# Key L2 normalisation in the delta-rule groups: row sums and a logarithm/exponential root on the Scalar engine, with the stage schedule shifted to match

A Trainium2 kernel in raw Bass, reviewed for correctness before it was run.

## The reference

~~~python
import jax, jax.numpy as jnp
from jax import lax
import numpy as np
D_MODEL = 2048
BATCH = 1
SEQ = 256
DEPTH = 1
PLE_DIM = 256
EPS = 1e-6
GM_CHUNK = 128
GM_GROUP_DIM = 128
GM_GROUPS = D_MODEL // 256
GM_WIDTH = GM_GROUPS * GM_GROUP_DIM
DN_HEAD_DIM = 128
DN_HEADS = D_MODEL // DN_HEAD_DIM
DN_WIDTH = DN_HEADS * DN_HEAD_DIM
DN_CONV = 4
DN_CHUNK = 64
D_FF = ((-(-(8 * D_MODEL) // 3) + 255) // 256) * 256
IN_SIZES = (2 * GM_WIDTH, 3 * DN_WIDTH, DN_WIDTH, DN_HEADS, DN_HEADS, 2 * D_MODEL)
IN_WIDTH = sum(IN_SIZES)
IN_SPLIT_POINTS = tuple(int(c) for c in np.cumsum(IN_SIZES)[:-1])
kernel_name = "hybrid_gmlp_gated_deltanet_block"
def rms_norm(x, gain):
    xf = x.astype(jnp.float32)
    xf = xf * lax.rsqrt(jnp.mean(xf * xf, axis=-1, keepdims=True) + EPS)
    return (xf * gain.astype(jnp.float32)).astype(x.dtype)
def l2norm(x):
    return x * lax.rsqrt(jnp.sum(x * x, axis=-1, keepdims=True) + EPS)
def chunked_spatial_gating(uv, v_gain, w_s, b_s):
    b, s, _ = uv.shape
    u, v = jnp.split(uv, 2, axis=-1)
    v = rms_norm(v, v_gain)
    v = v.reshape(b, s // GM_CHUNK, GM_CHUNK, GM_GROUPS, GM_GROUP_DIM)
    causal = jnp.tril(jnp.ones((GM_CHUNK, GM_CHUNK), dtype=bool))
    w = jnp.where(causal[None], w_s, 0.0)
    sv = jnp.einsum('gts,bnsgc->bntgc', w, v) + jnp.transpose(b_s)[None, None, :, :, None]
    return u * sv.reshape(b, s, GM_WIDTH)
def causal_short_conv(x, w):
    c = x.shape[-1]
    y = lax.conv_general_dilated(
        x, w[:, None, :].astype(x.dtype), window_strides=(1,),
        padding=((DN_CONV - 1, 0),), dimension_numbers=('NWC', 'WIO', 'NWC'),
        feature_group_count=c)
    return jax.nn.silu(y)
def gated_delta_rule(q, k, v, g, beta):
    out_dtype = v.dtype
    f32 = jnp.float32
    b, s, h, dk = q.shape
    dv = v.shape[-1]
    n = s // DN_CHUNK
    q = l2norm(q.astype(f32)) * (dk ** -0.5)
    k = l2norm(k.astype(f32))
    v = v.astype(f32)
    def chunks(t):
        t = t.reshape((b, n, DN_CHUNK, h) + t.shape[3:])
        return jnp.moveaxis(t, 3, 1)
    q, k, v = chunks(q), chunks(k), chunks(v)
    g = jnp.cumsum(chunks(g.astype(f32)), axis=-1)
    beta = chunks(beta.astype(f32))
    tril = jnp.tril(jnp.ones((DN_CHUNK, DN_CHUNK), dtype=bool))
    strict = jnp.tril(jnp.ones((DN_CHUNK, DN_CHUNK), dtype=bool), -1)
    diff = g[..., :, None] - g[..., None, :]
    decay = jnp.where(tril, jnp.exp(jnp.where(tril, diff, 0.0)), 0.0)
    k_beta = k * beta[..., None]
    m = jnp.where(strict, jnp.einsum('bhnid,bhnjd->bhnij', k_beta, k) * decay, 0.0)
    rhs = jnp.concatenate([v * beta[..., None], k_beta * jnp.exp(g)[..., None]], axis=-1)
    sol = lax.linalg.triangular_solve(m, rhs, left_side=True, lower=True, unit_diagonal=True)
    u_c, w_c = sol[..., :dv], sol[..., dv:]
    qk = jnp.einsum('bhnid,bhnjd->bhnij', q, k) * decay
    g_last = g[..., -1]
    q_dec = q * jnp.exp(g)[..., None]
    k_tail = k * jnp.exp(g_last[..., None] - g)[..., None]
    def step(state, xs):
        qk_i, u_i, w_i, qd_i, kt_i, gl_i = xs
        v_new = u_i - jnp.einsum('bhcd,bhde->bhce', w_i, state)
        o = jnp.einsum('bhcd,bhde->bhce', qd_i, state) + jnp.einsum('bhij,bhje->bhie', qk_i, v_new)
        state = state * jnp.exp(gl_i)[..., None, None] + jnp.einsum('bhcd,bhce->bhde', kt_i, v_new)
        return state, o
    xs = tuple(jnp.moveaxis(t, 2, 0) for t in (qk, u_c, w_c, q_dec, k_tail, g_last))
    state0 = jnp.zeros((b, h, dk, dv), f32)
    _, o = lax.scan(step, state0, xs)
    o = jnp.transpose(o, (1, 0, 3, 2, 4)).reshape(b, s, h, dv)
    return o.astype(out_dtype)
def setup_inputs(seed: int = 0) -> dict:
    key = jax.random.key(seed)
    ks = jax.random.split(key, 24)
    f32 = jnp.float32
    def normal(k, shape, scale):
        return jax.random.normal(k, shape, f32) * scale
    def gain(k, shape):
        return 1.0 + 0.02 * jax.random.normal(k, shape, f32)
    L = DEPTH
    x = jax.random.normal(ks[0], (BATCH, SEQ, D_MODEL), f32)
    p = jax.random.normal(ks[1], (DEPTH, BATCH, SEQ, PLE_DIM), f32)
    norm_mix = gain(ks[2], (L, D_MODEL))
    w_in = normal(ks[3], (L, D_MODEL, IN_WIDTH), D_MODEL ** -0.5)
    gm_v_norm = gain(ks[4], (L, GM_WIDTH))
    gm_w_s = normal(ks[5], (L, GM_GROUPS, GM_CHUNK, GM_CHUNK), GM_CHUNK ** -0.5)
    gm_b_s = 1.0 + 0.1 * jax.random.normal(ks[6], (L, GM_GROUPS, GM_CHUNK), f32)
    dn_conv_w = normal(ks[7], (L, DN_CONV, 3 * DN_WIDTH), DN_CONV ** -0.5)
    dn_a_log = jnp.log(jax.random.uniform(ks[8], (L, DN_HEADS), f32, 1.0, 16.0))
    dt = jnp.exp(jax.random.uniform(ks[9], (L, DN_HEADS), f32, np.log(1e-3), np.log(1e-1)))
    dn_dt_bias = dt + jnp.log(-jnp.expm1(-dt))
    dn_out_norm = gain(ks[10], (L, DN_HEAD_DIM))
    w_branch_a = normal(ks[11], (L, GM_WIDTH, D_MODEL), GM_WIDTH ** -0.5)
    w_branch_b = normal(ks[12], (L, DN_WIDTH, D_MODEL), DN_WIDTH ** -0.5)
    w_out = normal(ks[13], (L, D_MODEL, D_MODEL), D_MODEL ** -0.5)
    norm_ffn = gain(ks[14], (L, D_MODEL))
    w_gate_up = normal(ks[15], (L, D_MODEL, 2 * D_FF), D_MODEL ** -0.5)
    w_down = normal(ks[16], (L, D_FF, D_MODEL), D_FF ** -0.5)
    ple_norm = gain(ks[17], (L, D_MODEL))
    w_ple_gate = normal(ks[18], (L, D_MODEL, D_MODEL), D_MODEL ** -0.5)
    w_ple_proj = normal(ks[19], (L, PLE_DIM, D_MODEL), PLE_DIM ** -0.5)
    norm_final = gain(ks[20], (D_MODEL,))
    return {"x": x, "p": p, "norm_mix": norm_mix, "w_in": w_in, "gm_v_norm": gm_v_norm,
            "gm_w_s": gm_w_s, "gm_b_s": gm_b_s, "dn_conv_w": dn_conv_w, "dn_a_log": dn_a_log,
            "dn_dt_bias": dn_dt_bias, "dn_out_norm": dn_out_norm, "w_branch_a": w_branch_a,
            "w_branch_b": w_branch_b, "w_out": w_out, "norm_ffn": norm_ffn, "w_gate_up": w_gate_up,
            "w_down": w_down, "ple_norm": ple_norm, "w_ple_gate": w_ple_gate,
            "w_ple_proj": w_ple_proj, "norm_final": norm_final}
def reference(x, p, norm_mix, w_in, gm_v_norm, gm_w_s, gm_b_s, dn_conv_w, dn_a_log, dn_dt_bias,
              dn_out_norm, w_branch_a, w_branch_b, w_out, norm_ffn, w_gate_up, w_down,
              ple_norm, w_ple_gate, w_ple_proj, norm_final):
    b, s, _ = x.shape
    for i in range(DEPTH):
        h = rms_norm(x, norm_mix[i])
        proj = h @ w_in[i]
        gm_uv, dn_qkv, dn_z, dn_beta, dn_a, gate_logits = jnp.split(proj, IN_SPLIT_POINTS, axis=-1)
        y_a = chunked_spatial_gating(jax.nn.gelu(gm_uv, approximate=False), gm_v_norm[i], gm_w_s[i], gm_b_s[i])
        qkv = causal_short_conv(dn_qkv, dn_conv_w[i])
        q, k, v = jnp.split(qkv, 3, axis=-1)
        q = q.reshape(b, s, DN_HEADS, DN_HEAD_DIM)
        k = k.reshape(b, s, DN_HEADS, DN_HEAD_DIM)
        v = v.reshape(b, s, DN_HEADS, DN_HEAD_DIM)
        beta = jax.nn.sigmoid(dn_beta)
        g = -jnp.exp(dn_a_log[i].astype(jnp.float32)) * jax.nn.softplus(
            dn_a.astype(jnp.float32) + dn_dt_bias[i].astype(jnp.float32))
        o = gated_delta_rule(q, k, v, g, beta)
        o = rms_norm(o, dn_out_norm[i]) * jax.nn.silu(dn_z.reshape(b, s, DN_HEADS, DN_HEAD_DIM))
        y_b = o.reshape(b, s, DN_WIDTH)
        gate_a, gate_b = jnp.split(jax.nn.sigmoid(gate_logits), 2, axis=-1)
        merged = gate_a * (y_a @ w_branch_a[i]) + gate_b * (y_b @ w_branch_b[i])
        x = x + merged @ w_out[i]
        h = rms_norm(x, norm_ffn[i])
        f_gate, f_up = jnp.split(h @ w_gate_up[i], 2, axis=-1)
        x = x + (jax.nn.silu(f_gate) * f_up) @ w_down[i]
        ple_gate = jax.nn.sigmoid(rms_norm(x, ple_norm[i]) @ w_ple_gate[i])
        x = x + ple_gate * (p[i] @ w_ple_proj[i])
    return rms_norm(x, norm_final)
_drawn_inputs = setup_inputs
def setup_inputs(seed=0):
    import zlib
    import numpy as np
    out = dict(_drawn_inputs(seed))
    spreads = {}
    factors = {'norm_mix': 3.931,
     'gm_v_norm': 34.712,
     'dn_out_norm': 38.169,
     'norm_ffn': 13.637,
     'ple_norm': 200.0,
     'norm_final': 23.832,
     'gm_b_s': 4.299,
     'w_ple_gate': 21.872,
     'p': 8.0,
     'w_ple_proj': 8.0}
    for name, (base, spread) in spreads.items():
        noise = np.random.default_rng([zlib.crc32(name.encode()), seed]).standard_normal(out[name].shape)
        drawn = base * np.exp(spread * noise) if base else spread * noise
        out[name] = __import__('jax').numpy.asarray(drawn.astype(out[name].dtype))
    for name, factor in factors.items():
        out[name] = (out[name] * factor).astype(out[name].dtype)
    return out
~~~

## The kernel before

This version passed the check below.

Parts that the change does not touch are left out, as marked.

~~~python
import numpy as np
import concourse.bass as bass
from concourse import mybir
F32 = mybir.dt.float32
F32R = mybir.dt.float32r
ACT = mybir.ActivationFunctionType
ALU = mybir.AluOpType
ds = bass.ds
P = 128
SEQ = 256
D = 2048
TILES = SEQ // P
KD = D // P
HEADS = 16
GROUP = 4
NGROUPS = HEADS // GROUP
GM = 1024
GMT = GM // P
FF = 5632
KF = FF // P
PLE = 256
COLS = 512
HALF_K = 2
RING = 4
LEAD = 3
EPS = 1e-6
BIG = 1e30
HID = D // P // HALF_K
HGM = GM // P // HALF_K
HFF = KF // HALF_K
NB = D // COLS
FB = FF // COLS
BLK_U, BLK_V, BLK_Q, BLK_K, BLK_DV, BLK_Z, BLK_GA, BLK_GB = 0, 2, 4, 8, 12, 16, 20, 24
C_MIX, C_FFN, C_PLE, C_FIN, C_GMV, C_DNO, C_CONV = 0, 16, 32, 48, 64, 72, 73
NCOL = C_CONV + 4 * 48
PLAN = [("qkv", 4, 3 * HID, (2, 1)), ("uv", 1, 4 * HID, (2, 2)), ("z", 2, 2 * HID, (1, 1)),
# ... lines 37 to 44 left out
TOTAL = _h
# ... lines 46 to 50 left out
def build(nc, win, wba, wa, wb, wo, wgu, wd, wpg, wpp, xT_d, pT_d, cols_d, hv_d, gmw_d, gmb_d, out_d):
    scratch_m = nc.dram_tensor("inv_in", (8, 4, 32, 32), F32, kind="Internal").ap()
    scratch_x = nc.dram_tensor("inv_out", (8, 4, 8, 4, 32), F32, kind="Internal").ap()
    cursor = [(nc.sbuf_base + 63) // 64 * 64]
    def at(name, shape, dt, offset=None):
        size = int(np.prod(shape[1:])) * 4
        if offset is None:
# ... lines 58 to 60 left out
    def sem(name):
        return nc.alloc_semaphore(name)
# ... lines 63 to 116 left out
    flo = shared("flo", [P, KF, SEQ], F32R, 44)
    pw = shared("pw", [P, KD, SEQ], F32, 0)
    cols = at("cols", [P, NCOL], F32)
    ones = at("ones", [P, P], F32)
    R = at("R", [P, SEQ], F32)
    Rt = at("Rt", [P, SEQ], F32)
    hv = at("hv", [48, 3], F32)
    tok = at("tok", [P, 5, TILES, HEADS], F32)
    selg = at("selg", [48, GROUP], F32)
    length = at("length", [P, 3, 8], F32)
    rcol = at("rcol", [P, TILES], F32)
    vsum = at("vsum", [P, 2, TILES], F32)
    vrms = at("vrms", [P, TILES], F32)
    sqsum = at("sqsum", [P, 2, SEQ], F32)
    t = [at(f"t{n}", [P, GROUP, SEQ], F32) for n in range(3)]
    pre_at = cursor[0]
    pre = at("pre", [P, GROUP, SEQ + 4], F32)
    phi = at("phi", [P, PLE // P, SEQ], F32R, offset=pre_at)
    plo = at("plo", [P, PLE // P, SEQ], F32R, offset=pre_at + 2048)
    acc = [nc.alloc_psum_tensor(f"acc{n}", [P, 2, COLS], F32) for n in range(2)]
    ps = [nc.alloc_psum_tensor(f"ps{n}", [P, 2, COLS], F32) for n in range(2)]
    psf = [x[:].rearrange("p a n -> p (a n)") for x in ps]
    def heads(flat, width):
        return flat.rearrange("p (h n) -> p h n", n=width)
    accv = [heads(a[:].rearrange("p a n -> p (a n)"), SEQ) for a in acc]
    psv = [heads(x, SEQ) for x in psf]
    psq = [heads(x, P) for x in psf]
    raw_in = [sem(f"raw_in{n}") for n in range(RING)]
    hi_done, lo_done, half_used = sem("hi_done"), sem("lo_done"), sem("half_used")
    acc_read = [sem(f"acc_read{n}") for n in range(2)]
    cols_in, x_in, ba_in, gm_in = sem("cols_in"), [sem(f"x_in{n}") for n in range(4)], sem("ba_in"), sem("gm_in")
    pool_step, waits_carried = sem("pool_step"), sem("waits_carried")
    consts_made, wba_scaled = sem("consts_made"), sem("wba_scaled")
    sq_added, sq_summed, mean_inv, r_done = sem("sq_added"), sem("sq_summed"), sem("mean_inv"), sem("r_done")
    x0_gain, x0_sq, x0_hi, x0_lo = sem("x0_gain"), sem("x0_sq"), sem("x0_hi"), sem("x0_lo")
    ba_out, rcol_out, rcol_done = sem("ba_out"), sem("rcol_out"), sem("rcol_done")
    ba_dve, ba_act, tok_T, tok_done = sem("ba_dve"), sem("ba_act"), sem("tok_T"), sem("tok_done")
    tok_eg = sem("tok_eg")
    pre_done, conv_mac, conv_done, conv_silu = sem("pre_done"), sem("conv_mac"), sem("conv_done"), sem("conv_silu")
    convv_silu = sem("convv_silu")
    qk_sq, sel_done, g_out = sem("qk_sq"), sem("sel_done"), sem("g_out")
    qk_len, qk_mean, k_inv, k_rooted, k_diag_done, k_rows_out = (sem("qk_len"), sem("qk_mean"), sem("k_inv"), sem("k_rooted"),
                                                                 sem("k_diag_done"), sem("k_rows_out"))
    k_normed, diff_done, decay_done, qdec_done = sem("k_normed"), sem("diff_done"), sem("decay_done"), sem("qdec_done")
    gram_m_out, gram_q_out, negm_done, qkT_done = sem("gram_m_out"), sem("gram_q_out"), sem("negm_done"), sem("qkT_done")
    kT_out, vT_out, k_scaled, v_scaled = sem("kT_out"), sem("vT_out"), sem("k_scaled"), sem("v_scaled")
    m_stored, m_in, x_inv, x_stored, invT_placed, inv_zero = (sem("m_stored"), sem("m_in"), sem("x_inv"), sem("x_stored"),
                                                           sem("invT_placed"), sem("inv_zero"))
    g_copied, exp_done = sem("g_copied"), sem("exp_done")
    merge_out, merge_act, merge_dve = sem("merge_out"), sem("merge_act"), sem("merge_dve")
    delta_out, delta_act, delta_dve = sem("delta_out"), sem("delta_act"), sem("delta_dve")
    o_len, o_mean, o_root, o_diag, o_rows, ps_free = (sem("o_len"), sem("o_mean"), sem("o_root"), sem("o_diag"), sem("o_rows"),
                                                      sem("ps_free"))
    o_gained, diagT_in, eye_made, diag_turned = sem("o_gained"), sem("diagT_in"), sem("eye_made"), sem("diag_turned")
    gm_masked, v_gelu, v_mean, v_root, v_normed = sem("gm_masked"), sem("v_gelu"), sem("v_mean"), sem("v_root"), sem("v_normed")
# ... lines 172 to 237 left out
    with nc.Block() as block:
# ... lines 239 to 293 left out
        def _(pool):
# ... lines 295 to 297 left out
                pool.wait_ge(pool_step, value)
            g.memset(ones[:], 1.0).then_inc(consts_made, 1)
            chain(g.memset(ident[:], 0.0), 1)
            g.affine_select(out=ident[:], in_=ident[:], compare_op=ALU.not_equal, fill=1.0, base=0,
                            pattern=[[-1, P]], channel_multiplier=1).then_inc(consts_made, 1)
            chain(g.memset(mask_m[:], 0.0), 2)
            g.affine_select(out=mask_m[:], in_=mask_m[:], compare_op=ALU.is_gt, fill=BIG, base=0,
                            pattern=[[-1, P]], channel_multiplier=1).then_inc(consts_made, 1)
            chain(g.memset(mask_q[:], 0.0), 3)
            g.affine_select(out=mask_q[:], in_=mask_q[:], compare_op=ALU.is_ge, fill=-BIG, base=0,
                            pattern=[[1, P]], channel_multiplier=-1).then_inc(consts_made, 1)
            g.memset(bg[:], 0.0).then_inc(consts_made, 1)
            g.memset(pre[:, :, 0:4], 0.0).then_inc(consts_made, 1)
            chain(g.memset(sqsum[:], 0.0), 4)
            g.memset(inv[:], 0.0)
            g.memset(invT[:], 0.0).then_inc(inv_zero, 1)
            g.memset(blk_eye[:], 0.0).then_inc(eye_made, 1)
            pool.wait_ge(eye_made, 1)
            for q in range(4):
                g.memset(blk_eye[32 * q:32 * q + 32].rearrange("p i c -> p (i c)")[:, 8 * q:256:33], 1.0).then_inc(eye_made, 1)
                pool.wait_ge(eye_made, q + 2)
            for q in range(8):
                pool.wait_ge(x0_sq, q + 1)
                g.tensor_tensor(sqsum[:], sqsum[:], piece(t[1], q % 2), ALU.add).then_inc(sq_added, 1)
                pool.wait_ge(sq_added, q + 1)
            pool.wait_ge(cols_in, 16)
            pool.wait_ge(ba_in, 32)
            g.tensor_tensor(wba_sb[:], wba_sb[:], bc(cols[:, C_MIX:C_MIX + KD], 48), ALU.mult).then_inc(wba_scaled, 1)
            INV_STEPS = 63
            def invert(d, v):
                chain(g.tensor_copy(blk_x[:], blk_eye[:]), v + 1)
                pool.wait_ge(m_in, 64 * (d + 1))
                for j in range(31):
                    r, c = 31 - j, j // 4 + 1
                    tmp = blk_t[:, 0:r, 0:c]
                    chain(g.tensor_tensor(tmp, blk_m[:, j + 1:32, j:j + 1].to_broadcast([P, r, c]),
                                          blk_x[:, j:j + 1, 0:c].to_broadcast([P, r, c]), ALU.mult), v + 2 + 2 * j)
                    chain(g.tensor_tensor(blk_x[:, j + 1:32, 0:c], blk_x[:, j + 1:32, 0:c], tmp, ALU.add), v + 3 + 2 * j)
                carry_wait(pool)
                g.tensor_copy(blk_xT[:], blk_x[:].rearrange("p i c -> p c i")).then_inc(x_inv, 1)
# ... lines 338 to 356 left out
            def residual(n):
# ... lines 358 to 361 left out
                with pool.Fori(0, 2) as i:
                    for q in range(4):
                        pool.wait_ge(s["sq"], 4 * i + q + 1)
                        g.tensor_tensor(sqsum[:], sqsum[:], piece(t[1], q % 2), ALU.add).then_inc(s["added"], 1)
                        pool.wait_ge(s["added"], 4 * i + q + 2)
            residual(0)
# ... lines 368 to 374 left out
            for b in range(NB):
# ... lines 376 to 381 left out
                for j in range(2):
                    q = 2 * b + j
                    pool.wait_ge(ple_sq, q + 1)
                    if b < NB - 1:
                        g.tensor_tensor(sqsum[:], sqsum[:], piece(t[1], j), ALU.add).then_inc(sq_added, 1)
                    g.tensor_tensor(tiles(xT, b, j), tiles(xT, b, j),
                                    bc(cols[:, C_FIN + 4 * b + 2 * j:C_FIN + 4 * b + 2 * j + 2], SEQ), ALU.mult).then_inc(ple_gain, 1)
# ... lines 389 to 395 left out
        def _(pe):
            mm = nc.tensor.matmul
            def gemm(phase, i, n0, halves, buf, use, xhi, xlo, rows=False, after=None):
                acc_free(pe, phase, i, buf, use)
                for n in range(halves):
# ... lines 401 to 416 left out
            def tok_columns():
# ... lines 418 to 420 left out
                for m in range(TILES):
                    last = nc.tensor.transpose(psf[1][:, m * 80:m * 80 + 80], bg[:, m * P:(m + 1) * P], ident[0:80, 0:80])
                last.then_inc(tok_T, 1)
            def first_sum():
# ... lines 425 to 430 left out
            def tok_tile(ap, h, m):
                return ap[:, h, m * P:(m + 1) * P]
            def columns(src, n, signal):
                for h in range(GROUP):
                    for m in range(TILES):
                        c = 8 * n + 2 * h + m
                        last = mm(psf[0][:, c:c + 1], tok_tile(src, h, m), ones[:, 0:1], start=True, stop=True)
                last.then_inc(signal, 1)
            def rows(src, signal):
                for b in range(2):
                    last = mm(ps[0][:, b], ones[:], piece(src, b).rearrange("p h n -> p (h n)"), start=True, stop=True)
                last.then_inc(signal, 1)
            def k_columns(g):
                pe.wait_ge(qk_sq, 2 * g + 1)
                columns(t[1], 1, qk_len)
            def k_rows(g):
                pe.wait_ge(k_diag_done, g + 1)
                rows(t[1], k_rows_out)
            def q_columns(g):
                pe.wait_ge(qk_sq, 2 * g + 2)
                pe.wait_ge(ps_free, g + 1)
                columns(t[0], 0, qk_len)
            def g_rows(g):
                if isinstance(g, int):
                    pe.wait_ge(ps_free, 1)
                else:
                    pe.wait_ge(qkT_done, g)
                pe.wait_ge(sel_done, g + 1)
                for h in range(GROUP):
                    last = mm(psv[1][:, h], selg[32:48, h:h + 1].to_broadcast([16, P]), bg[32:48, :], start=True, stop=True)
                last.then_inc(g_out, 1)
            def gram_m(g):
                if isinstance(g, int):
                    pe.wait_ge(g_copied, 1)
                else:
                    pe.wait_ge(o_gained, g)
                    pe.wait_ge(delta_act, 3 * g)
                pe.wait_ge(k_normed, g + 1)
                for m in range(TILES):
                    for h in range(GROUP):
                        last = mm(psq[1][:, 4 * m + h], tok_tile(kn, h, m), tok_tile(kn, h, m), start=True, stop=True)
                last.then_inc(gram_m_out, 1)
            def transpose_k(g):
                pe.wait_ge(negm_done, g + 1)
                for m in range(TILES):
                    for h in range(GROUP):
                        last = nc.tensor.transpose(psq[1][:, 4 * m + h], tok_tile(kn, h, m), ident[:])
                last.then_inc(kT_out, 1)
            def gram_q(g):
                pe.wait_ge(conv_silu, 2 * g + 2)
                pe.wait_ge(k_scaled, 2 * g + 2)
                for m in range(TILES):
                    for h in range(GROUP):
                        last = mm(psq[1][:, 4 * m + h], tok_tile(kn, h, m), tok_tile(conv[0], h, m), start=True, stop=True)
                last.then_inc(gram_q_out, 1)
            def q_gram_columns(g):
                gram_q(g)
                q_columns(g)
            def last_rows(d):
                return NGROUPS if isinstance(d, int) else d + 2
            def transpose_v(d):
                pe.wait_ge(convv_silu, d + 1)
                pe.wait_ge(qkT_done, d + 1)
                pe.wait_ge(g_copied, last_rows(d))
                for m in range(TILES):
                    for h in range(GROUP):
                        last = nc.tensor.transpose(psq[1][:, 4 * m + h], tok_tile(conv[2], h, m), ident[:])
                last.then_inc(vT_out, 1)
            PAIRS = ((0, 32), (64, 96))
            def merge32_a(d):
                pe.wait_ge(diagT_in, 16 * (d + 1))
                pe.wait_ge(qk_mean, 2 * d + 2)
                carry_wait(pe)
                for a, (top, low) in enumerate(PAIRS):
                    for x in range(8):
                        last = mm(ps[0][top:top + 32, a, 32 * x:32 * x + 32], negm[low:low + 32, x, top:top + 32],
                                  diagT[low:low + 32, x], start=True, stop=True)
                last.then_inc(merge_out, 1)
            def merge32_b(d):
                pe.wait_ge(merge_act, 5 * d + 2)
                pe.wait_ge(diag_turned, d + 1)
                pe.wait_ge(v_scaled, 2 * d + 2)
                carry_wait(pe)
                for a, (top, low) in enumerate(PAIRS):
# ... lines 515 to 552 left out
                last.then_inc(delta_out, 1)
            def outputs(d):
                pe.wait_ge(delta_act, 3 * d + 2)
                pe.wait_ge(qdec_done, d + 1)
                for h in range(GROUP):
                    mm(psv[1][:, h, 0:P], vnew[:, h], qkT[:, h], start=True, stop=True)
                    mm(psv[1][:, h, P:SEQ], vnew[:, 4 + h], qkT[:, 4 + h], start=True, stop=False)
                    last = mm(psv[1][:, h, P:SEQ], state[:, h], qdec[:, h], start=False, stop=True)
                last.then_inc(delta_out, 1)
            def o_columns(d, g=None):
                pe.wait_ge(delta_act, 3 * d + 3)
                if g is not None:
                    pe.wait_ge(k_normed, g + 1)
                columns(t[2], 2, o_len)
            def o_row(d):
                pe.wait_ge(o_diag, d + 1)
                rows(t[2], o_rows)
            FINISH = {3: transpose_v, 5: merge32_a, 6: merge32_b, 7: merge64_a, 8: merge64_b, 9: first_tile, 10: carry,
                      11: second_tile, 12: outputs}
            FIRST = {15: g_rows, 16: gram_m, 18: transpose_k, 22: q_gram_columns}
            START = {1: g_rows, 14: gram_m, 18: transpose_k, 22: q_gram_columns}
            def stages(d, g, n0):
                steps = {}
                def put(n, f, *a):
                    if n0 <= n < n0 + HID:
                        steps.setdefault(n - n0, []).append(lambda: f(*a))
                if d is not None:
                    for n, f in FINISH.items():
                        put(n, f, d)
                    put(13, o_columns, d, g)
                    put(14, o_row, d)
                if g is not None:
                    put(11, k_columns, g)
                    put(12, k_rows, g)
                    for n, f in (FIRST if isinstance(g, int) else START).items():
                        put(n, f, g)
                return steps
            def group(g, d, extra=({}, {}), last=({}, {})):
                for p, buf, use in ((0, 0, 0), (1, 1, 0), (2, 0, 1)):
                    after = {n: (lambda fs: lambda: [f() for f in fs])(fs) for n, fs in stages(d, g, p * HID).items()}
                    if p < 2:
                        after.update(extra[p])
                        for n, f in last[p].items():
                            after[n] = (lambda a, b: lambda: (a(), b()))(after[n], f) if n in after else f
                    gemm("qkv", g, p * HID, HID, buf, use, ahi, alo, after=after)
            group(0, None, extra=({1: x_part(1), 3: x_part(2), 5: lambda: (x_part(3)(), first_sum()), 6: beta_a},
                                  {}), last=({}, {4: tok_columns}))
            with pe.Fori(1, NGROUPS) as g:
                group(g, g - 1)
            def spatial():
# ... lines 603 to 605 left out
                for x in range(GMT):
                    for m in range(TILES):
                        last = mm(psv[x // 4][:, x % 4, m * P:(m + 1) * P], vg[:, m, x * P:(x + 1) * P], gmw[:, x], start=True, stop=True)
                last.then_inc(sv_out, 1)
            for p, buf in ((0, 0), (1, 1)):
# ... lines 611 to 666 left out
        def _(act):
# ... lines 668 to 671 left out
            def root(n):
                act.wait_ge(mean_inv, 2 * n + 2)
                f(R[:], Rt[:], ACT.Sqrt).then_inc(r_done, 1)
            def x_hi(c):
                act.wait_ge(x0_gain, c + 1)
# ... lines 677 to 687 left out
            x_square(0)
            x_square(1)
            def silu_qk(c, p, g):
                act.wait_ge(conv_done, 12 * g + 4 * (p + 1))
                f(conv[c][:], conv[c][:], ACT.Silu).then_inc(conv_silu, 1)
                act.wait_ge(conv_silu, 2 * g + p + 1)
                f(t[c][:], conv[c][:], ACT.Square).then_inc(qk_sq, 1)
            def silu_k(g):
                silu_qk(1, 0, g)
            def silu_q(g):
                silu_qk(0, 1, g)
            def k_root(d):
                act.wait_ge(k_inv, d + 1)
                f(length[:, 1], length[:, 1], ACT.Sqrt).then_inc(k_rooted, 1)
            def g_exp(d):
                act.wait_ge(g_copied, d + 1)
                f(vnew[:, 4:8], gb[:, :, P:SEQ], ACT.Exp).then_inc(exp_done, 1)
            def g_copy(d):
                act.wait_ge(g_out, d + 1)
                f(gb[:], psv[1], ACT.Copy).then_inc(g_copied, 1)
            def decay_m(d):
                act.wait_ge(diff_done, 2 * d + 1)
                f(negm[:], negm[:], ACT.Exp, scale=-1.0).then_inc(decay_done, 1)
            def decay_q(d):
                act.wait_ge(diff_done, 2 * d + 2)
                f(qkT[:], qkT[:], ACT.Exp).then_inc(decay_done, 1)
            def silu_v(d):
                act.wait_ge(conv_done, 12 * d + 12)
                f(conv[2][:], conv[2][:], ACT.Silu).then_inc(convv_silu, 1)
            def copy_p32(d):
                act.wait_ge(merge_out, 4 * d + 1)
# ... lines 719 to 733 left out
            def square_o(d):
                act.wait_ge(delta_out, 5 * d + 5)
                f(t[2][:], psv[1], ACT.Square).then_inc(delta_act, 1)
            def o_rt(d):
                act.wait_ge(o_mean, 2 * d + 2)
                f(length[:, 2], length[:, 2], ACT.Sqrt).then_inc(o_root, 1)
            def store_m(g):
                act.wait_ge(negm_done, g + 1)
                carry_wait(act)
                for a in range(4):
                    act.dma_start(scratch_m[:, a].rearrange("x i j -> i x j"),
                                  negm[32 * a:32 * a + 32, :, 32 * a:32 * a + 32]).then_inc(m_stored, 16)
            def load_m(g):
                act.wait_ge(m_stored, 64 * (g + 1))
                carry_wait(act)
# ... lines 749 to 751 left out
            def store_x(d):
                act.wait_ge(x_inv, d + 1)
                carry_wait(act)
                for q in range(4):
                    act.dma_start(scratch_x[:, :, :, q].rearrange("x a c i -> (x a) c i"),
                                  blk_xT[32 * q:32 * q + 32]).then_inc(x_stored, 16)
            def load_diag(d):
                act.wait_ge(x_stored, 64 * (d + 1))
                carry_wait(act)
                act.dma_start(diagT[:], scratch_x.rearrange("x a c q i -> (a c q) x i")).then_inc(diagT_in, 16)
            FINISH = {2: (silu_v,), 3: (store_x,), 4: (load_diag,), 6: (copy_p32,), 7: (copy_inv,), 10: (copy_v0,), 12: (copy_v1,),
                      13: (square_o,), 14: (o_rt,)}
            FIRST = {10: (silu_k,), 12: (k_root,), 15: (g_copy,), 16: (decay_m,), 17: (store_m, g_exp, decay_q), 18: (load_m,), 21: (silu_q,)}
            START = {2: (g_copy,), 10: (silu_k,), 11: (decay_m,), 12: (k_root,), 15: (store_m,), 16: (load_m, g_exp, decay_q), 21: (silu_q,)}
            def beta_g():
                act.wait_ge(ba_dve, 1)
                f(bg[0:16, :], g1[0:16, :], ACT.Sigmoid).then_inc(ba_act, 1)
                f(hv[32:48, 2:3], hv[32:48, 1:2], ACT.Exp).then_inc(ba_act, 1)
                act.wait_ge(ba_dve, 3)
                f(g2[32:48, :], g2[32:48, :], ACT.Exp, scale=-1.0).then_inc(ba_act, 1)
                act.wait_ge(ba_act, 3)
                f(g2[32:48, :], g2[32:48, :], ACT.Ln, bias=1.0).then_inc(ba_act, 1)
            def tails():
                act.wait_ge(ba_dve, 7)
                f(bg[64:80, 0:P], bg[32:48, 0:P], ACT.Exp, bias=bg[32:48, P - 1:P], scale=-1.0).then_inc(ba_act, 1)
            def tok_exp():
                act.wait_ge(tok_done, 2)
                f(tok[:, 3], tok[:, 1], ACT.Exp).then_inc(tok_eg, 1)
            for n in range(3 * HID):
                split_hi(act, "qkv", 0, n)
# ... lines 782 to 822 left out
            for n in range(4 * HID):
# ... lines 824 to 828 left out
                if n == 18:
                    act.wait_ge(v_mean, 3)
                    f(vrms[:], vrms[:], ACT.Sqrt).then_inc(v_root, 1)
                if n in (23, 31):
                    u_block(n // 8 - 2)
# ... lines 834 to 907 left out
        def _(dve):
# ... lines 909 to 912 left out
            def mean(n):
                dve.wait_ge(sq_summed, n + 1)
                v.tensor_scalar(Rt[:], psf[0][:, 0:SEQ], 1.0 / D, EPS, ALU.mult, ALU.add).then_inc(mean_inv, 1)
                dve.wait_ge(mean_inv, 2 * n + 1)
                v.reciprocal(Rt[:], Rt[:]).then_inc(mean_inv, 1)
            def x_gain(c):
                dve.wait_ge(x_in[c], 16)
# ... lines 920 to 943 left out
            def convolve(c, p, g, pair):
                for tap in range(4):
                    for n in range(2):
                        h = 2 * pair + n
                        y = conv[c][:, h]
                        w = cols[:, ds(C_CONV + tap * 48 + c * HEADS + GROUP * g + h, 1)]
                        src = pre[:, h, 1 + tap:1 + tap + SEQ]
                        if tap == 0:
                            ins = v.tensor_scalar(y, src, w, None, ALU.mult)
                        else:
                            dve.wait_ge(conv_mac, 36 * g + 12 * p + 6 * pair + 2 * (tap - 1) + n + 1)
                            ins = v.scalar_tensor_tensor(y, src, w, y, ALU.mult, ALU.add)
                        ins.then_inc(conv_done if tap == 3 else conv_mac, 1)
            def conv_a(c, p):
                return lambda g: convolve(c, p, g, 0)
            def conv_b(c, p):
                return lambda g: convolve(c, p, g, 1)
            def k_mean(g):
                dve.wait_ge(qk_len, 2 * g + 1)
                x = length[:, 1]
                v.tensor_scalar(x, psf[0][:, 8:16], EPS, None, ALU.add).then_inc(qk_mean, 1)
                dve.wait_ge(qk_mean, 2 * g + 1)
                v.reciprocal(x, x).then_inc(k_inv, 1)
            def q_mean(g):
                dve.wait_ge(qk_len, 2 * g + 2)
                v.tensor_scalar(length[:, 0], psf[0][:, 0:8], EPS, P * EPS, ALU.add, ALU.mult).then_inc(qk_mean, 1)
            def diagonal(c, signal):
                v.tensor_tensor(t[c][:].rearrange("p h (m n) -> p (h m) n", n=P), over(ident[:], 8), bc(length[:, c], P),
                                ALU.mult).then_inc(signal, 1)
            def k_diag(g):
                dve.wait_ge(k_rooted, g + 1)
                diagonal(1, k_diag_done)
            def norm_k(g):
                dve.wait_ge(k_rows_out, g + 1)
                v.tensor_tensor(kn[:], psv[0], conv[1][:], ALU.mult).then_inc(k_normed, 1)
            def decay_q(g):
                dve.wait_ge(conv_silu, 2 * g + 2)
                dve.wait_ge(exp_done, g + 1)
                v.tensor_tensor(qdec[:], conv[0][:, :, P:SEQ], vnew[:, 4:8, :], ALU.mult).then_inc(qdec_done, 1)
            def token(k, m, h, d):
                return tok[:, k, m, ds(GROUP * d + h, 1)]
            def tokens(k, m, d):
                return bc(tok[:, k, m, ds(GROUP * d, GROUP)], P)
            def diff_m(d):
                dve.wait_ge(g_copied, d + 1)
                for m in range(TILES):
                    for h in range(GROUP):
                        x = v.scalar_tensor_tensor(negm[:, 4 * m + h], gb[:, h, m * P:(m + 1) * P], token(1, m, h, d), mask_m[:],
                                                   ALU.subtract, ALU.max)
                x.then_inc(diff_done, 1)
            def diff_q(d):
                for m in range(TILES):
                    for h in range(GROUP):
                        x = v.scalar_tensor_tensor(qkT[:, 4 * m + h], gb[:, h, m * P:(m + 1) * P], token(1, m, h, d), mask_q[:],
                                                   ALU.subtract, ALU.min)
                x.then_inc(diff_done, 1)
            def make_negm(d):
                dve.wait_ge(gram_m_out, d + 1)
                dve.wait_ge(decay_done, 2 * d + 1)
# ... lines 1003 to 1032 left out
            def copy_nwT(d):
                dve.wait_ge(delta_out, 5 * d + 2)
                v.tensor_scalar(nwT[:], psq[1][:, 4:8], -1.0, None, ALU.mult).then_inc(delta_dve, 1)
            def copy_state(d):
                dve.wait_ge(delta_out, 5 * d + 3)
                v.tensor_copy(state[:], psq[0][:, 0:4]).then_inc(delta_dve, 1)
            def o_inv(d):
                dve.wait_ge(o_len, d + 1)
                v.scalar_tensor_tensor(length[:, 2], psf[0][:, 16:24], 1.0 / P, length[:, 0], ALU.mult, ALU.add).then_inc(o_mean, 1)
                dve.wait_ge(o_mean, 2 * d + 1)
                v.reciprocal(length[:, 2], length[:, 2]).then_inc(o_mean, 1)
            def o_gain(d):
                dve.wait_ge(delta_act, 3 * d + 3)
                v.tensor_scalar(oT[:, ds(GROUP * d, GROUP)], psv[1], cols[:, C_DNO:C_DNO + 1], None, ALU.mult).then_inc(o_gained, 1)
            def o_diagonal(d):
                dve.wait_ge(o_root, d + 1)
                diagonal(2, o_diag)
            def norm_o(d):
                dve.wait_ge(o_gained, d + 1)
                dve.wait_ge(o_rows, d + 1)
                o = oT[:, ds(GROUP * d, GROUP)]
                v.tensor_tensor(o, o, psv[0], ALU.mult).then_inc(ps_free, 1)
            def select_heads(g):
                v.tensor_copy(selg[32:48, :], ident[32:48, ds(32 + GROUP * g, GROUP)]).then_inc(sel_done, 1)
            FINISH = {0: (make_qkT, conv_a(2, 2)), 1: (conv_b(2, 2),), 4: (scale_v,), 5: (turn_diag,), 7: (copy_invT32,), 8: (copy_p64,),
                      9: (copy_invT64,), 10: (copy_nwT,), 11: (copy_state,), 13: (o_gain,), 14: (o_inv, o_diagonal), 15: (norm_o,)}
            FIRST = {11: (select_heads,), 12: (k_mean, k_diag), 13: (norm_k,), 16: (diff_m, make_negm), 17: (diff_q,),
                     18: (conv_a(0, 1),), 19: (conv_b(0, 1),), 20: (scale_k,), 21: (decay_q,), 23: (q_mean,)}
            START = {0: (select_heads,), 10: (diff_m,), 12: (k_mean, k_diag), 13: (norm_k,), 15: (make_negm,), 16: (diff_q,),
                     18: (conv_a(0, 1),), 19: (conv_b(0, 1),), 20: (scale_k,), 21: (decay_q,), 23: (q_mean,)}
            CONV_K = {8: conv_a(1, 0), 9: conv_b(1, 0)}
            def steps(n, d, g):
                if g is not None:
                    for stage in (FIRST if isinstance(g, int) else START).get(n, ()):
                        stage(g)
                if d is not None:
                    for stage in FINISH.get(n, ()):
                        stage(d)
                if g is not None and n in CONV_K:
                    CONV_K[n](g)
            def beta_a():
                dve.wait_ge(ba_out, 1)
                v.tensor_tensor(g1[:], psf[1][0:48, 0:SEQ], R[0:48, :], ALU.mult).then_inc(ba_dve, 1)
                dve.wait_ge(ba_dve, 1)
                v.tensor_scalar(g1[32:48, :], g1[32:48, :], hv[32:48, 0:1], None, ALU.add).then_inc(ba_dve, 1)
                dve.wait_ge(ba_dve, 2)
                v.scalar_tensor_tensor(g2[32:48, :], g1[32:48, :], -1.0, g1[32:48, :], ALU.mult, ALU.max).then_inc(ba_dve, 1)
                dve.wait_ge(rcol_out, 1)
                v.tensor_copy(rcol[:], psf[0][:, COLS:COLS + TILES]).then_inc(rcol_done, 1)
            def sum_g():
                dve.wait_ge(ba_act, 4)
                v.scalar_tensor_tensor(g1[32:48, :], g1[32:48, :], 0.0, g2[32:48, :], ALU.max, ALU.add).then_inc(ba_dve, 1)
                dve.wait_ge(ba_dve, 4)
                v.tensor_scalar(g2[32:48, :], g1[32:48, :], hv[32:48, 2:3], -1.0, ALU.mult, ALU.mult).then_inc(ba_dve, 1)
                dve.wait_ge(ba_dve, 5)
                for m in range(TILES):
                    v.tensor_tensor_scan(bg[32:48, m * P:(m + 1) * P], ones[32:48, :], g2[32:48, m * P:(m + 1) * P], 0.0,
                                         ALU.mult, ALU.add).then_inc(ba_dve, 1)
            def tok_copy():
                dve.wait_ge(tok_T, 1)
# ... lines 1093 to 1095 left out
                dve.wait_ge(tok_done, 3)
                v.tensor_scalar(tok[:, 4], tok[:, 0], -1.0, None, ALU.mult).then_inc(tok_done, 1)
                dve.wait_ge(tok_eg, 1)
                v.tensor_tensor(tok[:, 3], tok[:, 3], tok[:, 0], ALU.mult).then_inc(tok_done, 1)
# ... lines 1100 to 1120 left out
            def v_norm():
                dve.wait_ge(v_gelu, 8)
                v.tensor_tensor(vrms[:], vsum[:, 0], vsum[:, 1], ALU.add).then_inc(v_mean, 1)
                dve.wait_ge(v_mean, 1)
                v.tensor_scalar(vrms[:], vrms[:], 1.0 / GM, EPS, ALU.mult, ALU.add).then_inc(v_mean, 1)
                dve.wait_ge(v_mean, 2)
                v.reciprocal(vrms[:], vrms[:]).then_inc(v_mean, 1)
            def v_scale():
                dve.wait_ge(v_root, 1)
                for m in range(TILES):
                    v.tensor_scalar(vg[:, m], vg[:, m], vrms[:, m:m + 1], None, ALU.mult).then_inc(v_normed, 1)
            def u_block(b):
                acc_full(dve, "uv", 0, (b + 3) * HID)
# ... lines 1134 to 1186 left out
            with dve.Fori(0, NB) as i:
# ... lines 1188 to 1200 left out
                for j in range(2):
                    v.tensor_tensor(piece(t[2], j), piece(t[0], j), piece(t[1], j), ALU.add).then_inc(mix_prod, 1)
                take_lo(mhi, mlo, t[2], i, mix_hi, mix_lo, 2 * i)
            def residual(n, phase, halves, gain):
                s = res[n]
                with dve.Fori(0, 2) as i:
                    for b in range(2):
# ... lines 1208 to 1210 left out
                        for j in range(2):
                            v.tensor_tensor(tiles(xT, 2 * i + b, j), piece(accv[b], j), tiles(xT, 2 * i + b, j), ALU.add).then_inc(s["x"], 1)
                        dve.wait_ge(s["x"], q + 2)
                        dve.sem_inc(acc_read[b], 1)
# ... lines 1215 to 1245 left out
            for i in range(2):
                for b in range(2):
# ... lines 1248 to 1255 left out
                    for j in range(2):
# ... lines 1257 to 1259 left out
                        dve.wait_ge(ple_prod, 4 * i + 2 * b + j + 1)
                        v.tensor_tensor(tiles(xT, 2 * i + b, j), tiles(xT, 2 * i + b, j), piece(t[0], j), ALU.add).then_inc(ple_x, 1)
            mean(3)
            dve.wait_ge(r_done, 4)
# ... lines 1264 to 1272 left out
def kernel(**inputs):
# ... lines 1274 to 1300 left out
    args = [nc.dram_tensor(f"in_{k}", x.shape, mybir.dt.from_np(x.dtype), kind="ExternalInput").ap() for k, x in arrays.items()]
    out = nc.dram_tensor("out_T", (P, KD, SEQ), F32, kind="ExternalOutput").ap()
# ... lines 1303 to 1307 left out
~~~

## The change

The inverse length of each key is now formed in broadcast layout. All-ones matmuls sum the squared keys over the partitions into `ps[0]`, and the Scalar engine computes exp(-0.5·ln(sum + eps)) into `t[1]`. The Vector engine multiplies that by `conv[1]` to give `kn`. This removes the key column sums, the reciprocal, the square root, the diagonal expansion and the second matmul pass, along with their round trips between engines. Later stages of the loop groups move by one step so that each engine reaches them when their inputs are due.

~~~diff
--- before.py
+++ after.py
@@ -125,8 +125,9 @@
     selg = at("selg", [48, GROUP], F32)
     length = at("length", [P, 3, 8], F32)
     rcol = at("rcol", [P, TILES], F32)
     vsum = at("vsum", [P, 2, TILES], F32)
+    epsc = at("epsc", [P, 1], F32)
     vrms = at("vrms", [P, TILES], F32)
     sqsum = at("sqsum", [P, 2, SEQ], F32)
     t = [at(f"t{n}", [P, GROUP, SEQ], F32) for n in range(3)]
     pre_at = cursor[0]
@@ -154,10 +155,10 @@
     tok_eg = sem("tok_eg")
     pre_done, conv_mac, conv_done, conv_silu = sem("pre_done"), sem("conv_mac"), sem("conv_done"), sem("conv_silu")
     convv_silu = sem("convv_silu")
     qk_sq, sel_done, g_out = sem("qk_sq"), sem("sel_done"), sem("g_out")
-    qk_len, qk_mean, k_inv, k_rooted, k_diag_done, k_rows_out = (sem("qk_len"), sem("qk_mean"), sem("k_inv"), sem("k_rooted"),
-                                                                 sem("k_diag_done"), sem("k_rows_out"))
+    qk_len, qk_mean, eps_made, k_logged, k_rooted, k_rows_out = (sem("qk_len"), sem("qk_mean"), sem("eps_made"), sem("k_logged"),
+                                                                 sem("k_rooted"), sem("k_rows_out"))
     k_normed, diff_done, decay_done, qdec_done = sem("k_normed"), sem("diff_done"), sem("decay_done"), sem("qdec_done")
     gram_m_out, gram_q_out, negm_done, qkT_done = sem("gram_m_out"), sem("gram_q_out"), sem("negm_done"), sem("qkT_done")
     kT_out, vT_out, k_scaled, v_scaled = sem("kT_out"), sem("vT_out"), sem("k_scaled"), sem("v_scaled")
     m_stored, m_in, x_inv, x_stored, invT_placed, inv_zero = (sem("m_stored"), sem("m_in"), sem("x_inv"), sem("x_stored"),
@@ -306,8 +307,9 @@
             chain(g.memset(mask_q[:], 0.0), 3)
             g.affine_select(out=mask_q[:], in_=mask_q[:], compare_op=ALU.is_ge, fill=-BIG, base=0,
                             pattern=[[1, P]], channel_multiplier=-1).then_inc(consts_made, 1)
             g.memset(bg[:], 0.0).then_inc(consts_made, 1)
+            g.memset(epsc[:], EPS).then_inc(eps_made, 1)
             g.memset(pre[:, :, 0:4], 0.0).then_inc(consts_made, 1)
             chain(g.memset(sqsum[:], 0.0), 4)
             g.memset(inv[:], 0.0)
             g.memset(invT[:], 0.0).then_inc(inv_zero, 1)
@@ -439,13 +441,10 @@
             def rows(src, signal):
                 for b in range(2):
                     last = mm(ps[0][:, b], ones[:], piece(src, b).rearrange("p h n -> p (h n)"), start=True, stop=True)
                 last.then_inc(signal, 1)
-            def k_columns(g):
+            def k_rows(g):
                 pe.wait_ge(qk_sq, 2 * g + 1)
-                columns(t[1], 1, qk_len)
-            def k_rows(g):
-                pe.wait_ge(k_diag_done, g + 1)
                 rows(t[1], k_rows_out)
             def q_columns(g):
                 pe.wait_ge(qk_sq, 2 * g + 2)
                 pe.wait_ge(ps_free, g + 1)
@@ -498,9 +497,9 @@
                 last.then_inc(vT_out, 1)
             PAIRS = ((0, 32), (64, 96))
             def merge32_a(d):
                 pe.wait_ge(diagT_in, 16 * (d + 1))
-                pe.wait_ge(qk_mean, 2 * d + 2)
+                pe.wait_ge(qk_mean, d + 1)
                 carry_wait(pe)
                 for a, (top, low) in enumerate(PAIRS):
                     for x in range(8):
                         last = mm(ps[0][top:top + 32, a, 32 * x:32 * x + 32], negm[low:low + 32, x, top:top + 32],
@@ -561,17 +560,17 @@
                 last.then_inc(delta_out, 1)
             def o_columns(d, g=None):
                 pe.wait_ge(delta_act, 3 * d + 3)
                 if g is not None:
-                    pe.wait_ge(k_normed, g + 1)
+                    pe.wait_ge(k_logged, g + 1)
                 columns(t[2], 2, o_len)
             def o_row(d):
                 pe.wait_ge(o_diag, d + 1)
                 rows(t[2], o_rows)
             FINISH = {3: transpose_v, 5: merge32_a, 6: merge32_b, 7: merge64_a, 8: merge64_b, 9: first_tile, 10: carry,
                       11: second_tile, 12: outputs}
             FIRST = {15: g_rows, 16: gram_m, 18: transpose_k, 22: q_gram_columns}
-            START = {1: g_rows, 14: gram_m, 18: transpose_k, 22: q_gram_columns}
+            START = {1: g_rows, 15: gram_m, 18: transpose_k, 22: q_gram_columns}
             def stages(d, g, n0):
                 steps = {}
                 def put(n, f, *a):
                     if n0 <= n < n0 + HID:
@@ -581,9 +580,8 @@
                         put(n, f, d)
                     put(13, o_columns, d, g)
                     put(14, o_row, d)
                 if g is not None:
-                    put(11, k_columns, g)
                     put(12, k_rows, g)
                     for n, f in (FIRST if isinstance(g, int) else START).items():
                         put(n, f, g)
                 return steps
@@ -696,10 +694,12 @@
                 silu_qk(1, 0, g)
             def silu_q(g):
                 silu_qk(0, 1, g)
             def k_root(d):
-                act.wait_ge(k_inv, d + 1)
-                f(length[:, 1], length[:, 1], ACT.Sqrt).then_inc(k_rooted, 1)
+                act.wait_ge(k_rows_out, d + 1)
+                f(t[1][:], psv[0], ACT.Ln, bias=epsc[:, 0:1]).then_inc(k_logged, 1)
+                act.wait_ge(k_logged, d + 1)
+                f(t[1][:], t[1][:], ACT.Exp, scale=-0.5).then_inc(k_rooted, 1)
             def g_exp(d):
                 act.wait_ge(g_copied, d + 1)
                 f(vnew[:, 4:8], gb[:, :, P:SEQ], ACT.Exp).then_inc(exp_done, 1)
             def g_copy(d):
@@ -760,10 +760,11 @@
                 carry_wait(act)
                 act.dma_start(diagT[:], scratch_x.rearrange("x a c q i -> (a c q) x i")).then_inc(diagT_in, 16)
             FINISH = {2: (silu_v,), 3: (store_x,), 4: (load_diag,), 6: (copy_p32,), 7: (copy_inv,), 10: (copy_v0,), 12: (copy_v1,),
                       13: (square_o,), 14: (o_rt,)}
-            FIRST = {10: (silu_k,), 12: (k_root,), 15: (g_copy,), 16: (decay_m,), 17: (store_m, g_exp, decay_q), 18: (load_m,), 21: (silu_q,)}
-            START = {2: (g_copy,), 10: (silu_k,), 11: (decay_m,), 12: (k_root,), 15: (store_m,), 16: (load_m, g_exp, decay_q), 21: (silu_q,)}
+            act.wait_ge(eps_made, 1)
+            FIRST = {10: (silu_k,), 13: (k_root,), 15: (g_copy,), 16: (decay_m,), 17: (store_m, g_exp, decay_q), 18: (load_m,), 21: (silu_q,)}
+            START = {2: (g_copy,), 10: (silu_k,), 11: (decay_m,), 13: (k_root,), 16: (store_m,), 17: (load_m, g_exp, decay_q), 21: (silu_q,)}
             def beta_g():
                 act.wait_ge(ba_dve, 1)
                 f(bg[0:16, :], g1[0:16, :], ACT.Sigmoid).then_inc(ba_act, 1)
                 f(hv[32:48, 2:3], hv[32:48, 1:2], ACT.Exp).then_inc(ba_act, 1)
@@ -957,26 +958,17 @@
             def conv_a(c, p):
                 return lambda g: convolve(c, p, g, 0)
             def conv_b(c, p):
                 return lambda g: convolve(c, p, g, 1)
-            def k_mean(g):
-                dve.wait_ge(qk_len, 2 * g + 1)
-                x = length[:, 1]
-                v.tensor_scalar(x, psf[0][:, 8:16], EPS, None, ALU.add).then_inc(qk_mean, 1)
-                dve.wait_ge(qk_mean, 2 * g + 1)
-                v.reciprocal(x, x).then_inc(k_inv, 1)
             def q_mean(g):
-                dve.wait_ge(qk_len, 2 * g + 2)
+                dve.wait_ge(qk_len, g + 1)
                 v.tensor_scalar(length[:, 0], psf[0][:, 0:8], EPS, P * EPS, ALU.add, ALU.mult).then_inc(qk_mean, 1)
             def diagonal(c, signal):
                 v.tensor_tensor(t[c][:].rearrange("p h (m n) -> p (h m) n", n=P), over(ident[:], 8), bc(length[:, c], P),
                                 ALU.mult).then_inc(signal, 1)
-            def k_diag(g):
+            def norm_k(g):
                 dve.wait_ge(k_rooted, g + 1)
-                diagonal(1, k_diag_done)
-            def norm_k(g):
-                dve.wait_ge(k_rows_out, g + 1)
-                v.tensor_tensor(kn[:], psv[0], conv[1][:], ALU.mult).then_inc(k_normed, 1)
+                v.tensor_tensor(kn[:], t[1][:], conv[1][:], ALU.mult).then_inc(k_normed, 1)
             def decay_q(g):
                 dve.wait_ge(conv_silu, 2 * g + 2)
                 dve.wait_ge(exp_done, g + 1)
                 v.tensor_tensor(qdec[:], conv[0][:, :, P:SEQ], vnew[:, 4:8, :], ALU.mult).then_inc(qdec_done, 1)
@@ -1055,11 +1047,11 @@
             def select_heads(g):
                 v.tensor_copy(selg[32:48, :], ident[32:48, ds(32 + GROUP * g, GROUP)]).then_inc(sel_done, 1)
             FINISH = {0: (make_qkT, conv_a(2, 2)), 1: (conv_b(2, 2),), 4: (scale_v,), 5: (turn_diag,), 7: (copy_invT32,), 8: (copy_p64,),
                       9: (copy_invT64,), 10: (copy_nwT,), 11: (copy_state,), 13: (o_gain,), 14: (o_inv, o_diagonal), 15: (norm_o,)}
-            FIRST = {11: (select_heads,), 12: (k_mean, k_diag), 13: (norm_k,), 16: (diff_m, make_negm), 17: (diff_q,),
+            FIRST = {11: (select_heads,), 14: (norm_k,), 16: (diff_m, make_negm), 17: (diff_q,),
                      18: (conv_a(0, 1),), 19: (conv_b(0, 1),), 20: (scale_k,), 21: (decay_q,), 23: (q_mean,)}
-            START = {0: (select_heads,), 10: (diff_m,), 12: (k_mean, k_diag), 13: (norm_k,), 15: (make_negm,), 16: (diff_q,),
+            START = {0: (select_heads,), 10: (diff_m,), 14: (norm_k,), 16: (make_negm, diff_q),
                      18: (conv_a(0, 1),), 19: (conv_b(0, 1),), 20: (scale_k,), 21: (decay_q,), 23: (q_mean,)}
             CONV_K = {8: conv_a(1, 0), 9: conv_b(1, 0)}
             def steps(n, d, g):
                 if g is not None:
~~~

## The check

The check is the build for the chip, then a run in the instruction-level simulator with its race detector on. The run must end, and the outputs must be finite and agree with the reference within bounds. The ways it can end:

A. it passes
B. a data race: two accesses to the same memory (SBUF, PSUM or DRAM) that nothing orders, a PSUM bank conflict among them
C. a semaphore race: a wait that different increments can meet, or an increment or clear that is not ordered with a wait and can change what the wait sees
D. deadlock or hang: instructions wait on each other for ever, whether the build finds the cycle, the simulator stops, or the run times out
E. NaN or inf turns up in an output or on the way
F. wrong values: finite, but they differ from the reference by more than the check allows
G. a read of memory that was never written or still holds another tile's data, or an access out of bounds
H. the build refuses the kernel: no space, an operand or instruction that the hardware rules do not allow, or a check of the builder such as low-precision accumulation
I. the chip stops the program with an error

## The review, before the run

**Mathematics and layout.** `t[1]` holds k² as [dim, head, token]. `rows(t[1], k_rows_out)` multiplies it by `ones`, so every partition of `ps[0]` receives the sum over the head dimension. `psv[0]` is the [P, 4, 256] view of those two banks, matching `t[1]` and `conv[1]`. The result is (sum + 1e-6)^(-1/2), as in the reference. The argument of `Ln` is at least about 1e-6, so no NaN arises. `Ln`, `Exp` and a bias given as a [P,1] slice were all in use before.

**`ps[0]`, the riskiest buffer.** `k_rows` no longer waits for `k_diag_done`; it waits only for `qk_sq`.
- In loop trips it follows `outputs(d)` at step 12. `outputs` waits for `delta_act >= 3*d + 2`, the count two of the three Scalar stages per group reach, which fits `copy_v1` done.
- `second_tile` needs the copied state, so `copy_state`'s read of bank 0 should already be ordered. The wait for it lies in the omitted lines.
- The next writer is `o_columns` at step 13, which now waits for `k_logged >= g + 1`. That is the correct signal, since `Ln` is the only reader of the row sums.
- `o_row` follows `o_diag`.
- `q_columns` waits for `ps_free`, and before it `gram_m` has waited for `k_normed`, which implies `k_logged`.

**First group.** `k_rows` now overwrites both banks after only the Vector engine's step 9, through `conv_done`, `silu_k` and `qk_sq`. `beta_a` on the Vector engine reads `psf[0][:, COLS:COLS + TILES]`, which is bank 1. Formerly `k_diag_done` (Vector step 12) covered that read, and `k_columns` touched only bank 0. The read stays ordered if `beta_a` is issued no later than the key convolution at steps 8 and 9. The PE produces its input at step 6, and `sum_g`, `tails` and `tok_columns` (step 12) must follow it, so an early placement is likely. The line itself is not shown. This place deserves the least trust.

**`t[1]`.**
- `Ln` overwrites it only after `k_rows_out`, so the PE has finished reading.
- `Exp` in place waits for `k_logged`.
- `norm_k` waits for `k_rooted`.
- The next `silu_k` waits for a `conv_done` that the Vector engine issues after `norm_k`.
- After the last group, the Scalar engine's `decay_q` has waited for `diff_q` (Vector step 16, after step 14).

**Counts.** `qk_len` and `qk_mean` now rise once per group. `q_mean` waits for `g + 1` and `merge32_a` for `d + 1`; both match over four groups. `k_rows_out`, `k_logged`, `k_rooted` and `k_normed` each rise once per group. `eps_made` rises once, and the Scalar engine waits for it before its group loop. Two semaphores leave and two arrive.

**Cycles.**
- PE 12 → Scalar 13 (`k_root`) → PE 13 (`o_columns`) and Vector 14 (`norm_k`) → PE 15 (`gram_m`) → Vector 16 (`make_negm`) → Scalar 16 (`store_m`). Every edge goes forward.
- `square_o` needs only PE 12, so its order against `k_root` in step 13 does not matter.
- `decay_q` on Scalar 17 needs Vector 16.
- In group 0, `tok_copy` waits for `tok_exp`. `tok_columns` runs after `k_rows` at PE 12, and `norm_k` moved later to Vector 14, so no inversion appears for a natural placement.

**Other buffers.** `kn` is rewritten after the previous `q_mean`, which follows `gram_q` on the PE. `vnew[:, 4:8]` is rewritten by `g_exp` after `square_o` has seen `outputs` finish. `negm` and `psq[1]` keep their `negm_done` guard for `transpose_k`.

**Space and numerics.** `epsc` adds a few bytes in a packed layout; the limit cannot be checked here. The Trainium skill (ScalarE: Activation LUTs) gives table-based error for `exp`, measured up to 165 ULP. That is about 1e-5 relative, and the kernel already relies on `Exp` for the decays.

A 83, B 7, C 1, D 3, E 0.5, F 2, G 0.5, H 2.5, I 0.5

Forecast: A

## The result

The version passed the check. It also gave the right result on a Trainium2 chip.

## An earlier try

An earlier version of this change failed with a data race:

~~~text
PsumBankConflict: PSUM bank conflict (core 0): Activation READ(ps0) and the earlier PE WRITE(ps0) both use PSUM bank 5, partitions 0-31, and nothing orders them: the earlier instruction is PE instruction #1014 and engine Activation is only synchronized with PE instructions through #1012. Two engines may not access one 2048-byte PSUM bank within the same 32-partition quadrant at the same time, reads included and whether or not their bytes overlap (here partitions 0-127 on PE and 0-127 on Activation): the bank is one single-ported RAM per partition and the hardware does not arbitrate. On trn2 the NEFF runs to completion and NRT reports TRAINIUM_NC_ERROR_TYPE_PSUM_COLLISION (NRT_EXEC_COMPLETED_WITH_ERR, code 1004), a colliding read can return corrupted data and a colliding Activation or DVE write is mostly dropped; measured for every pairing of a PE write, an Activation read or write and a DVE read or write in one block, clean across quadrants and across banks. Order the two with a semaphore wait, or put them on different banks. (neuron-cc's scheduler fences such pairs, in a pass concourse does not run; Tile serializes the accesses to each PSUM bank.)
[cut]
~~~

From that version to this one:

~~~diff
--- before.py
+++ after.py
@@ -563,31 +563,31 @@
                 if g is not None:
                     pe.wait_ge(k_logged, g + 1)
                 columns(t[2], 2, o_len)
             def o_row(d):
                 pe.wait_ge(o_diag, d + 1)
                 rows(t[2], o_rows)
             FINISH = {3: transpose_v, 5: merge32_a, 6: merge32_b, 7: merge64_a, 8: merge64_b, 9: first_tile, 10: carry,
                       11: second_tile, 12: outputs}
             FIRST = {15: g_rows, 16: gram_m, 18: transpose_k, 22: q_gram_columns}
-            START = {1: g_rows, 14: gram_m, 18: transpose_k, 22: q_gram_columns}
+            START = {1: g_rows, 15: gram_m, 18: transpose_k, 22: q_gram_columns}
             def stages(d, g, n0):
                 steps = {}
                 def put(n, f, *a):
                     if n0 <= n < n0 + HID:
                         steps.setdefault(n - n0, []).append(lambda: f(*a))
                 if d is not None:
                     for n, f in FINISH.items():
                         put(n, f, d)
                     put(13, o_columns, d, g)
                     put(14, o_row, d)
                 if g is not None:
-                    put(11, k_rows, g)
+                    put(12, k_rows, g)
                     for n, f in (FIRST if isinstance(g, int) else START).items():
                         put(n, f, g)
                 return steps
             def group(g, d, extra=({}, {}), last=({}, {})):
                 for p, buf, use in ((0, 0, 0), (1, 1, 0), (2, 0, 1)):
                     after = {n: (lambda fs: lambda: [f() for f in fs])(fs) for n, fs in stages(d, g, p * HID).items()}
                     if p < 2:
                         after.update(extra[p])
                         for n, f in last[p].items():
@@ -756,20 +756,20 @@
                     act.dma_start(scratch_x[:, :, :, q].rearrange("x a c i -> (x a) c i"),
                                   blk_xT[32 * q:32 * q + 32]).then_inc(x_stored, 16)
             def load_diag(d):
                 act.wait_ge(x_stored, 64 * (d + 1))
                 carry_wait(act)
                 act.dma_start(diagT[:], scratch_x.rearrange("x a c q i -> (a c q) x i")).then_inc(diagT_in, 16)
             FINISH = {2: (silu_v,), 3: (store_x,), 4: (load_diag,), 6: (copy_p32,), 7: (copy_inv,), 10: (copy_v0,), 12: (copy_v1,),
                       13: (square_o,), 14: (o_rt,)}
             act.wait_ge(eps_made, 1)
-            FIRST = {10: (silu_k,), 12: (k_root,), 15: (g_copy,), 16: (decay_m,), 17: (store_m, g_exp, decay_q), 18: (load_m,), 21: (silu_q,)}
-            START = {2: (g_copy,), 10: (silu_k,), 11: (decay_m,), 12: (k_root,), 15: (store_m,), 16: (load_m, g_exp, decay_q), 21: (silu_q,)}
+            FIRST = {10: (silu_k,), 13: (k_root,), 15: (g_copy,), 16: (decay_m,), 17: (store_m, g_exp, decay_q), 18: (load_m,), 21: (silu_q,)}
+            START = {2: (g_copy,), 10: (silu_k,), 11: (decay_m,), 13: (k_root,), 16: (store_m,), 17: (load_m, g_exp, decay_q), 21: (silu_q,)}
             def beta_g():
                 act.wait_ge(ba_dve, 1)
                 f(bg[0:16, :], g1[0:16, :], ACT.Sigmoid).then_inc(ba_act, 1)
                 f(hv[32:48, 2:3], hv[32:48, 1:2], ACT.Exp).then_inc(ba_act, 1)
                 act.wait_ge(ba_dve, 3)
                 f(g2[32:48, :], g2[32:48, :], ACT.Exp, scale=-1.0).then_inc(ba_act, 1)
                 act.wait_ge(ba_act, 3)
                 f(g2[32:48, :], g2[32:48, :], ACT.Ln, bias=1.0).then_inc(ba_act, 1)
             def tails():
@@ -1042,21 +1042,21 @@
             def norm_o(d):
                 dve.wait_ge(o_gained, d + 1)
                 dve.wait_ge(o_rows, d + 1)
                 o = oT[:, ds(GROUP * d, GROUP)]
                 v.tensor_tensor(o, o, psv[0], ALU.mult).then_inc(ps_free, 1)
             def select_heads(g):
                 v.tensor_copy(selg[32:48, :], ident[32:48, ds(32 + GROUP * g, GROUP)]).then_inc(sel_done, 1)
             FINISH = {0: (make_qkT, conv_a(2, 2)), 1: (conv_b(2, 2),), 4: (scale_v,), 5: (turn_diag,), 7: (copy_invT32,), 8: (copy_p64,),
                       9: (copy_invT64,), 10: (copy_nwT,), 11: (copy_state,), 13: (o_gain,), 14: (o_inv, o_diagonal), 15: (norm_o,)}
-            FIRST = {11: (select_heads,), 13: (norm_k,), 16: (diff_m, make_negm), 17: (diff_q,),
+            FIRST = {11: (select_heads,), 14: (norm_k,), 16: (diff_m, make_negm), 17: (diff_q,),
                      18: (conv_a(0, 1),), 19: (conv_b(0, 1),), 20: (scale_k,), 21: (decay_q,), 23: (q_mean,)}
-            START = {0: (select_heads,), 10: (diff_m,), 13: (norm_k,), 15: (make_negm,), 16: (diff_q,),
+            START = {0: (select_heads,), 10: (diff_m,), 14: (norm_k,), 16: (make_negm, diff_q),
                      18: (conv_a(0, 1),), 19: (conv_b(0, 1),), 20: (scale_k,), 21: (decay_q,), 23: (q_mean,)}
             CONV_K = {8: conv_a(1, 0), 9: conv_b(1, 0)}
             def steps(n, d, g):
                 if g is not None:
                     for stage in (FIRST if isinstance(g, int) else START).get(n, ()):
                         stage(g)
                 if d is not None:
                     for stage in FINISH.get(n, ()):
                         stage(d)
~~~

## Why

**The decisive place: `ps[0]` in the loop trips.** The removed `k_columns` wrote `psf[0][:, c:c + 1]` with c from 8 to 15, so it touched only the first bank of `ps[0]`. `rows` writes `ps[0][:, b]` for b = 0 and 1, so it touches both. The new `k_rows` therefore has a wider footprint than the stage that stood at step 11.

The earlier try put it there, with `put(11, k_rows, g)`, directly behind `second_tile`. It failed with a PSUM bank conflict between an Activation read of `ps0` and a PE write, in bank 5. Counting `acc`, `acc`, `ps`, `ps` at two banks each, bank 5 is the second bank of `ps[0]`.

The likely reader is `copy_v1`, although its body is not printed. The other Scalar readers fit poorly:
- `k_root` waits on `k_rows_out`, so it is ordered behind both row matmuls.
- `square_o` reads `psv[1]`.
- The Scalar copies at steps 6 and 7 precede `silu_k`, which `k_rows` awaits through `qk_sq`.
- `copy_v0` (body not printed) is scheduled at step 10, before `second_tile` at step 11, so it should be synchronized with less of the PE than the message says.

The numbers also fit. If `second_tile` ends at PE instruction #1012 and the wait in `k_rows` takes no number, the two row matmuls are #1013 (first bank) and #1014 (second bank).

**What orders it now.** `k_rows` is at step 12. `stages` puts `FINISH` first, so `outputs(d)` precedes it on the PE. `outputs` has `pe.wait_ge(delta_act, 3 * d + 2)`. `square_o` makes the third count of a group (`o_columns` waits for `3 * d + 3`), so this value covers the two copies before it. One existing wait now guards both `vnew` and `ps[0]`.

The same revision also moved `k_root`, `norm_k`, `gram_m`, `make_negm`, `store_m`, `load_m`, `g_exp` and the Scalar `decay_q`. No run tests moving `k_rows` alone. The lines suggest that its move removed the race and the others follow the new latency.

**After the row sums.** `Ln` is their only reader. The next writer, `o_columns`, has `pe.wait_ge(k_logged, g + 1)`. Without that wait it could write the first bank while `Ln` is reading it (not run). `o_row` writes both banks later, behind `o_diag`. With no finishing group, `q_columns` is safe because `gram_m` earlier waited for `k_normed`.

**`t[1]` in place.** `Ln` overwrites the squares only after `k_rows_out`, so the PE has read them. `Exp` waits for `k_logged`, and `norm_k` waits for `k_rooted`.

**Counts.** `qk_len` and `qk_mean` now rise once per group, and both waits were halved to match: `dve.wait_ge(qk_len, g + 1)` and `pe.wait_ge(qk_mean, d + 1)`. Had `2 * d + 2` stayed in `merge32_a`, its first use (d = 0, step 5) would need a second increment. `q_mean` makes that one only at step 23 of the same trip, so the engines would hang (not run).

**The constant.** `epsc` is set on the Pool engine before that engine's first wait on `x0_sq`. The Scalar engine waits for `eps_made` before any `Ln` that uses it. The memset does not depend on later Scalar work.

**Numbers.** exp(-0.5·ln(sum + eps)) is the reference's reciprocal root, and the argument stays positive. The check and the chip run both accept the result.

**Not settled.** The bodies of `second_tile` and `copy_v1` are partly or wholly left out, and so is the step at which the Vector engine issues `beta_a`, with its read behind `rcol_out`. For those the passing race detector is the evidence, not a printed line.

## On a chip

The Trainium skill (ScalarE: Activation LUTs) says each table is fitted to an error budget and is not exact to fp32. For this version the result reported above was right on a Trainium2 chip.

## The review in hindsight

The forecast was right. The deciding step was "In loop trips it follows `outputs(d)` at step 12", with `delta_act >= 3*d + 2` read as "`copy_v1` done". The earlier try bears this out: with `k_rows` one step sooner, ahead of that wait, the detector reported an unordered Scalar read of `ps0`.

One point was left out. The review gave least trust to the first group, where it noted that `k_columns` "touched only bank 0" while `k_rows` covers both banks. It did not carry that widening into the loop trips. There it shows that the old step 11 was no longer safe and that the order of `outputs` before `k_rows` within step 12 is the only printed guard. The `put` calls in `stages` fix that order, and the review stated it without quoting them.

## What to carry to other kernels

When one stage replaces another in a hand-made schedule, compare the PSUM banks each writes, not only the buffer name. A stage that wrote one bank may have been safe at a step where one writing two banks is not. For every newly covered bank, find the last access by each other engine and the wait on the writing engine that shows it has finished, since the Trainium skill (PSUM — Partial Sum Buffer) says the hardware does not arbitrate. When a stage that raised a shared semaphore is removed, recount every wait on it, including those in other engines.
